# A change to a kernel

A Trainium2 kernel in raw Bass. Each change is traced through the code before it is run; then its result is given, and at the end why.

## The inputs

From the reference program:

~~~python
D_MODEL = 1024
BATCH = 1
SEQ = 512
DEPTH = 2
N_MIXERS = 2
SB_HEADS = 16
SB_HEAD_DIM = D_MODEL // SB_HEADS
Q_BLOCK = 128
HG_EXPAND = 128
HG_HEADS = D_MODEL // HG_EXPAND
HG_KEY_DIM = HG_EXPAND
HG_VAL_DIM = D_MODEL // HG_HEADS
HG_CHUNK = 64
D_FF = 4 * D_MODEL
N_SB = (DEPTH + N_MIXERS - 1) // N_MIXERS
N_HG = DEPTH // N_MIXERS
EPS = 1e-6
CHUNK = 64
CONV_K = 4
GLA_HEADS = 4
GLA_DK = 64
GLA_DV = 128
GLA_QK = GLA_HEADS * GLA_DK
GLA_WIDTH = GLA_HEADS * GLA_DV
GLA_GATE_RANK = 16
GLA_GATE_TEMP = 16.0
DIFF_HEADS = 4
DIFF_DH = 64
DIFF_DV = 2 * DIFF_DH
DIFF_QK = DIFF_HEADS * 2 * DIFF_DH
DIFF_WIDTH = DIFF_HEADS * DIFF_DV
MIX_WIDTH = GLA_WIDTH + DIFF_WIDTH
GLA_CONV_WIDTH = 2 * GLA_QK + GLA_WIDTH
SPLIT_SIZES = (GLA_QK, GLA_QK, GLA_WIDTH, GLA_GATE_RANK, GLA_WIDTH,
               DIFF_QK, DIFF_QK, DIFF_WIDTH, DIFF_WIDTH)
IN_WIDTH = 2 * GLA_QK + 2 * GLA_WIDTH + GLA_GATE_RANK + 2 * DIFF_QK + 2 * DIFF_WIDTH
_drawn_inputs = setup_inputs
def setup_inputs(seed=0):
    out = dict(first_inputs(seed))
    for name, value in second_inputs(seed + 1).items():
        if name != "x":
            out[name + "_2"] = value
    return out
def setup_inputs(seed=0):
    import zlib
    import numpy as np
    out = dict(_drawn_inputs(seed))
    spreads = {}
    factors = {'norm_gains': 2.988,
     'sb_q_gain': 8.0,
     'sb_k_gain': 8.0,
     'hg_norm_gain': 8.0,
     'b_ada_2': 3.701,
     'norm_g_2': 8.0,
     'w_gk_2': 3.286,
     'b_gk_2': 8.0,
     'gla_norm_g_2': 8.0,
     'qn_g_2': 8.0,
     'kn_g_2': 8.0,
     'lam_q1_2': 8.0,
     'lam_k1_2': 8.0,
     'lam_q2_2': 6.952,
     'lam_k2_2': 8.0,
     'diff_norm_g_2': 8.0}
    for name, (base, spread) in spreads.items():
        noise = np.random.default_rng([zlib.crc32(name.encode()), seed]).standard_normal(out[name].shape)
        drawn = base * np.exp(spread * noise) if base else spread * noise
        out[name] = __import__('jax').numpy.asarray(drawn.astype(out[name].dtype))
    for name, factor in factors.items():
        out[name] = (out[name] * factor).astype(out[name].dtype)
    return out
~~~

## The kernel

This version passes the check below. Parts that the changes do not touch are left out, as marked.

~~~python
import math
from contextlib import ExitStack
import numpy as np
import concourse.bass as bass
from concourse import mybir
P = 128
SEQ = 512
D_MODEL = 1024
KT = D_MODEL // P
ST = SEQ // P
D_FF = 4 * D_MODEL
FH = D_FF // 2 // P
# ... lines 13 to 16 left out
DH = 64
PAIRS = D_MODEL // P
HG_HEADS = D_MODEL // P
CHUNK = 64
NCH = SEQ // CHUNK
DIFF_HEADS = 4
GLA_PAIRS = 2
GATE_RANK = 16
MOD_TILES = 3 * KT
# ... lines 26 to 32 left out
T_ATT = 0
T_ATT_O = T_ATT + 3 * PAIRS
T_MLP0 = T_ATT_O + KT
T_HG = T_MLP0 + 2 * (FH + 2 * KT)
T_HG_O = T_HG + 4 * HG_HEADS
T_MLP1 = T_HG_O + KT
T_B2 = T_MLP1 + 2 * (FH + 2 * KT)
B2_TILES = 1 + 6 * GLA_PAIRS + 4 * DIFF_HEADS + KT
T_END = T_B2 + 2 * B2_TILES
RAW = 4
# ... lines 43 to 52 stand in the diff
N_MATS = M_KEEP + ST
# ... lines 54 to 68 left out
class At:
    def __init__(self, rep, j=None, body=0):
        if isinstance(j, int):
            rep, j = rep + j * body, None
        self.rep, self.j, self.body = rep, j, body
    def __add__(self, k):
        return At(self.rep + k, self.j, self.body)
    def of(self, mul, add=0):
        v = self.rep * mul + add
        return v if self.j is None else self.j * (self.body * mul) + v
    @property
    def v(self):
        return self.of(1)
    def map(self, mul, add=0):
        return At(self.rep * mul + add, self.j, self.body * mul)
def build_program(nc, stream, ada_w, x_in, vecs_in, mats_in, lvmask_in, wgk_in, y_out):
    with ExitStack() as ctx:
# ... lines 86 to 92 left out
        h_hi = sb("h_hi", [P, KT, SEQ], F32R)
        h_lo = sb("h_lo", [P, KT, SEQ], F32R)
        raw = sb("raw", [P, RAW, KT, P], F32)
        w_hi = sb("w_hi", [P, 2, KT, P], F32R)
        w_lo = sb("w_lo", [P, 2, KT, P], F32R)
        a_hi0 = sb("a_hi0", [P, KT, SEQ], F32R)
        a_lo0 = sb("a_lo0", [P, KT, SEQ], F32R)
# ... lines 100 to 102 left out
        mod = sb("mod", [P, 2, MOD_TILES], F32)
        small = sb("small", [P, 32], F32)
        sml = sb("sml", [P, 64], F32)
        acc = sb("acc", [P, SEQ], F32)
        wgk = sb("wgk", [GATE_RANK, 2, 2 * P], F32)
        scr = sb("scr", [P, 17, SEQ], F32)
        with nc.sbuf_tensor("a_hi1", [P, KT, SEQ], F32R) as a_hi1, nc.sbuf_tensor("a_lo1", [P, KT, SEQ], F32R) as a_lo1:
            pass
        scr2 = sb("scr2", [P, 16, SEQ], F32)
# ... lines 112 to 115 left out
        ps_g = [psum(f"ps_g{i}", [P, SEQ]) for i in range(2)]
        ps_zt = ctx.enter_context(nc.psum_tensor("ps_zt", [P, 4, SEQ], F32))
        ps_z, ps_t = [ps_zt[:, i] for i in range(3)], ps_zt[:, 3]
        ps_o = psum("ps_o", [P, SEQ])
# ... lines 120 to 123 left out
        whi_ready = sem("whi_ready")
        wlo_ready = sem("wlo_ready")
        tile_used = sem("tile_used")
        x_ready = sem("x_ready")
        xsq_ready = sem("xsq_ready")
        acc_ready = sem("acc_ready")
        acc_zero = sem("acc_zero")
        nstat_ready = sem("nstat_ready")
        nln_done = sem("nln_done")
        nrstd_ready = sem("nrstd_ready")
        h_tmp = sem("h_tmp")
        scaled = sem("scaled")
        hhi_ready = sem("hhi_ready")
        h_ready = sem("h_ready")
# ... lines 138 to 141 left out
        def ev(name):
            if name not in s:
                s[name] = sem(name)
            return s[name]
        def vec(name, k=0):
            return vecs[:, VC[name] + k:VC[name] + k + 1]
        def raw_slot(t):
            return t.rep % (RAW - 1) if t.rep < T_ATT_O else (t.rep - T_ATT_O) % RAW
# ... lines 150 to 157 left out
        def split_hi(act, t):
            act.wait_ge(raw_in[raw_slot(t)], raw_count(t))
            if t.rep >= 2:
                act.wait_ge(tile_used, t.of(1, -1))
# ... lines 162 to 172 stand in the diff
                pe.wait_ge(*free)
            bank = ps_g[o % 2]
            for n, (k, kk) in enumerate(kts):
                if waits is not None:
                    waits(pe, k, 0)
                nc.tensor.matmul(bank[:], w_hi[:, t.rep % 2, kk], rhs(k)[0], start=(first and n == 0), stop=False)
            for k, kk in kts:
                if waits is not None:
                    waits(pe, k, 1)
                nc.tensor.matmul(bank[:], w_hi[:, t.rep % 2, kk], rhs(k)[1], start=False, stop=False)
            pe.wait_ge(wlo_ready, t.of(1, 1))
            for n, (k, kk) in enumerate(kts):
                ins = nc.tensor.matmul(bank[:], w_lo[:, t.rep % 2, kk], rhs(k)[0], start=False,
# ... lines 186 to 204 stand in the diff
            return a_hi(k), a_lo(k)
        ALL = [(k, k) for k in range(KT)]
# ... lines 207 to 217 stand in the diff
            act.activation(rstd_x, ps_s[:], ACT.Ln, bias=small[:, 0:1], scale=1.0 / D_MODEL).then_inc(nln_done, 1)
            act.wait_ge(nln_done, n + 1)
            act.activation(rstd_x, rstd_x, ACT.Exp, scale=power).then_inc(nrstd_ready, 1)
# ... lines 221 to 224 left out
        rstd_x = scr[:, 16]
        tmp_x = [scr[:, 14], scr[:, 15]]
        def norm_pe(pe, n):
            pe.wait_ge(mats_in_sem, 16)
            pe.wait_ge(acc_ready, KT * (n + 1))
# ... lines 230 to 258 stand in the diff
        def resid_dve(dve, t, d, r, q, gate=None, squares=True, down=False, nxt=None):
            dve.wait_ge(tile_used, t.of(1, 1))
            xd, bank = x[:, d.v], ps_g[(d if down else t).rep % 2][:]
            if down:
                dve.wait_ge(x_ready, r.v)
                nc.vector.tensor_tensor(tmp_x[0], bank, rstd_x, ALU.mult).then_inc(scaled, 1)
                dve.wait_ge(scaled, r.of(1, 1 - (KT if r.rep < 3 * KT else 2 * KT)))
                nc.vector.tensor_tensor(xd, tmp_x[0], xd, ALU.add).then_inc(x_ready, 1)
            elif gate is None:
                nc.vector.tensor_tensor(xd, bank, xd, ALU.add).then_inc(x_ready, 1)
            else:
                nc.vector.scalar_tensor_tensor(xd, bank, gate(d), xd, ALU.mult, ALU.add).then_inc(x_ready, 1)
            if nxt:
                early_lo(dve, nxt[0], d.v, nxt[1])
            if squares:
                sum_dve(dve, q)
# ... lines 275 to 278 left out
        def square_act(act, d, r, q, nxt=None):
# ... lines 280 to 336 left out
        class LogSig:
            def __init__(self, name, buf):
                self.buf = buf
                self.abs_ready, self.exp_done = sem(name + "_abs_ready"), sem(name + "_exp_done")
                self.ln_ready, self.ready = sem(name + "_ln_ready"), sem(name + "_ready")
            def dve_abs(self, dve, n, src):
                if n.rep:
                    dve.wait_ge(self.ready, n.v)
                absolute(self.buf, src).then_inc(self.abs_ready, 1)
            def act(self, act, n):
                act.wait_ge(self.abs_ready, n.of(1, 1))
                act.activation(self.buf, self.buf, ACT.Exp, scale=-1.0).then_inc(self.exp_done, 1)
                act.wait_ge(self.exp_done, n.of(1, 1))
                act.activation(self.buf, self.buf, ACT.Ln, bias=1.0).then_inc(self.ln_ready, 1)
            def dve_min(self, dve, n, src, dst):
                dve.wait_ge(self.ln_ready, n.of(1, 1))
                return nc.vector.scalar_tensor_tensor(dst, src, 0.0, self.buf, ALU.min,
                                                      ALU.subtract).then_inc(self.ready, 1)
# ... lines 355 to 359 left out
        Z_SIDE = [0, 1, 1, 0]
# ... lines 361 to 364 left out
        qk_ready, z_ready, abs_ready, e_done, l_ready = (ev("qk_ready"), ev("z_ready"), ev("abs_ready"),
                                                         ev("e_done"), ev("l_ready"))
        sp_ready, sum_ready, arg_ready, wexp_ready = ev("sp_ready"), ev("sum_ready"), ev("arg_ready"), ev("wexp_ready")
        wt_turned, wt_first, wt_second, pv_ready = ev("wt_turned"), ev("wt_first"), ev("wt_second"), ev("pv_ready")
        ohi_ready, olo_ready = ev("ohi_ready"), ev("olo_ready")
        def unit(a, j, add=0):
# ... lines 371 to 558 left out
        def pipelined(eng, step, n):
# ... lines 560 to 565 left out
            step(eng, None, At(n - 1), At(n - 2))
            step(eng, None, None, At(n - 1))
# ... lines 568 to 578 stand in the diff
                    split_hi(act, t + 2)
                if squares:
                    square_act(act, d, r, q, nxt)
            out_steps(act, step, T, R, Q)
# ... lines 583 to 590 stand in the diff
        ada_in = [sem(f"ada_in{i}") for i in range(ADA)]
        ada_mul, ada_part = ev("ada_mul"), ev("ada_part")
# ... lines 593 to 653 left out
        def ffn_act(act, m, T, n, R, Q, nxt=None):
# ... lines 655 to 698 left out
        def ffn_dve(dve, m, T, n, R, Q, nxt=None):
# ... lines 700 to 746 left out
        hpv_ready, hot_ready, hog_ready, hohi_ready, holo_ready, hzero = (
            ev("hpv_ready"), ev("hot_ready"), ev("hog_ready"), ev("hohi_ready"), ev("holo_ready"), ev("hzero"))
        ORDER_HG = [NL - 1] + list(range(NL - 1))
        EXP_HG = [0, 1, 2, 3, 7, 4, 5, 6]
# ... lines 751 to 982 left out
        def hg_sel_dve(dve, a, n):
# ... lines 984 to 989 left out
            dst, src, mask = blocks(sd_b, P), blocks(ps_z[n % 3][:], P), lvmask[:, ORDER_HG[n]]
            shape = [P, ST, P]
            if n:
                w = LEVELS[ORDER_HG[n]]
                dst, src = (v.rearrange("p i (b n) -> p i b n", n=2 * w)[:, :, :, w:2 * w] for v in (dst, src))
                mask, shape = blocks(mask, 2 * w)[:, :, w:2 * w], [P, ST, P // (2 * w), w]
            nc.vector.copy_predicated(dst, mask.unsqueeze(1).to_broadcast(shape), src).then_inc(hsel_done, 1)
        def hg_dve(dve, g, a, b):
            if a:
# ... lines 999 to 1010 stand in the diff
                dve.wait_ge(holo_ready, b.v)
                nc.vector.scalar_tensor_tensor(ot_b, ps_o[:], vec("hgg"), hrstd_b, ALU.mult,
                                               ALU.mult).then_inc(hot_ready, 1)
# ... lines 1014 to 1019 left out
            if b:
                dve.wait_ge(hohi_ready, b.of(1, 1))
                nc.vector.tensor_tensor(a_lo0[:, b.v], ot_b, a_hi0[:, b.v].bitcast(F32),
                                        ALU.subtract).then_inc(holo_ready, 1)
            if g: hg_front_dve(dve, g, 1, 0)
# ... lines 1025 to 1030 stand in the diff
            if g: hg_front_dve(dve, g, 2, 0)
# ... lines 1032 to 1037 stand in the diff
                hg_sel_dve(dve, a, 6)
            if g: hg_q_dve(dve, g)
            if a: hg_sel_dve(dve, a, 7)
        def hg_d_pool(pool, a, l):
            b, c, d = bb[a.rep % 2], cc[a.rep % 2], d_b[l % 2]
            pool.wait_ge(hc_ready, a.of(1, 1))
            pool.wait_ge(hkp_ready, exp_n(a, PREV_HG[l]) if l >= 2 else a.of(8))
            if l == 7:
                n = SEQ // P - 1
                nc.gpsimd.tensor_tensor(blocks(d[:, 0:n * P], P), blocks(c[:, 0:n * P], P),
                                        b[:, P - 1:n * P:P].unsqueeze(2).to_broadcast([P, n, P]),
                                        ALU.subtract).then_inc(hdk_ready, 1)
                return
            w = LEVELS[l]
            b, c, d = blocks(b, 2 * w), blocks(c, 2 * w), blocks(d, 2 * w)
            ref = b[:, :, w - 1:w].to_broadcast([P, SEQ // (2 * w), w])
# ... lines 1054 to 1072 stand in the diff
        for _c in range(4):
            OWN["gla"].setdefault(2 * _c + 1, []).extend([("taps", _c), ("evac", _c)])
            OWN["gla"].setdefault(2 * _c + 2, []).append(("ln", _c))
            OWN["gla"].setdefault(2 * _c + 3, []).append(("evac2", _c))
# ... lines 1077 to 1082 stand in the diff
            OWN["gla"].setdefault(2 * _c + (3 if _c == 4 else 2), []).insert(0 if _c == 4 else 3, ("evac3", _c))
# ... lines 1084 to 1093 left out
                                   8: [("pv",), ("square", "o")], 9: [("stat", "o")], 10: [("olo", "o")]}}
# ... lines 1095 to 1124 stand in the diff
                before = it
            return steps
        STEPS = schedule()
# ... lines 1128 to 1134 stand in the diff
            return l * len(SWISH) + SWISH.index((c, it)) + 1
        def item_n(it, l, per=1):
            return (l * (GLA_PAIRS if it[0] == "gla" else DIFF_HEADS) + it[1]) * per
        def parity(it):
            return ITEMS.index(it) % 2
        res = [[scr[:, 6 * i + k] for k in range(6)] for i in range(2)]
        cv_b, bls_b, gx_b, glr_b = [scr[:, 12], scr[:, 13]], scr[:, 14], scr[:, 15], scr[:, 16]
        gb_b = [scr2[:, 0], scr2[:, 1]]
        bsq_b, brstd_b, bot_b, bvT_b = (scr2[:, 2 + i] for i in range(4))
        dec_b, ktok_b, vtok_b = scr2[:, 6], scr2[:, 7], [scr2[:, 8], scr2[:, 9]]
        st_b = scr2[:, 10:12].rearrange("p a s -> p (a s)")
# ... lines 1146 to 1151 stand in the diff
                                                                ev("cv_done"), ev("dv_ready"))
        glr_ready, gate_ready, gx_ready, gb_ready = ev("glr_ready"), ev("gate_ready"), ev("gx_ready"), ev("gb_ready")
# ... lines 1154 to 1160 left out
        bog_ready, bohi_ready, bolo_ready = ev("bog_ready"), ev("bohi_ready"), ev("bolo_ready")
        N_BACK = 2 * GLA_PAIRS + DIFF_HEADS
# ... lines 1163 to 1172 stand in the diff
            h, c = divmod(tile - FIRST_TILE["diff", 0], 4)
            if c < 2:
                return bstd_used, nth(STATS, ("qk"[c], ("diff", h)), l).v + 1
            if c == 2:
                return dv_ready, item_n(("diff", h), l) + 1
            return bres_ready, swish_n(c, ("diff", h), l)
        def stat_src(name, it, l):
# ... lines 1180 to 1182 left out
            return (ps_z[2] if name == 1 else ps_o), M_ONES, P
# ... lines 1184 to 1199 stand in the diff
                    pe.wait_ge(glr_ready, l + 1)
                    pe.wait_ge(late_in, 32)
                    nc.tensor.matmul(ps_z[p][:], wgk[:, l, P * p:P * p + P], glr_b[0:GATE_RANK], start=True,
                                     stop=True).then_inc(gate_ready, 1)
# ... lines 1204 to 1210 stand in the diff
# ... lines 1211 to 1230 left out
                elif s[0] == "update":
                    pe.wait_ge(b_turn.done, nth(TURNS, ("k", it), l).v + 1)
                    for c in range(NCH):
                        r = slice(CHUNK * (c % 2), CHUNK * (c % 2) + CHUNK)
                        for m in range(2):
                            ins = nc.tensor.matmul(
# ... lines 1237 to 1240 left out
                    ins.then_inc(gu_ready, 1)
# ... lines 1242 to 1247 stand in the diff
                        cs = slice(CHUNK * c, CHUNK * c + CHUNK)
                        for m in range(2):
                            r = slice(DH * m, DH * m + DH)
                            ins = nc.tensor.matmul((ps_o if m == 0 else ps_z[2])[:, cs], st_b[r, P * c:P * c + P],
# ... lines 1252 to 1270 left out
                elif s[0] == "pv":
                    pe.wait_ge(dat_ready, (item_n(it, l) + 1) * ST)
                    pe.wait_ge(bog_ready, out_n(it, 0, l))
                    for i in range(ST):
                        ins = nc.tensor.matmul(ps_o[:, P * i:SEQ], res[parity(it)][2][:, P * i:P * i + P],
                                               at_b[:, i, P * i:SEQ], start=(i == 0), stop=(i == ST - 1))
                    ins.then_inc(dpv_ready, 1)
        def b2_act(act, l):
# ... lines 1279 to 1291 stand in the diff
                    p = s[1]
# ... lines 1293 to 1304 stand in the diff
                    b_ls.act(act, nth(SILUS, s[1:], l))
                elif s[0] == "exp":
                    act.wait_ge(b_ls.ready, nth(SILUS, s[1:], l).v + 1)
                    dst = res[parity(it)][s[1]]
# ... lines 1309 to 1329 left out
                elif s[0] == "stat":
                    n = nth(STATS, s[1:], l)
                    b_unit.width = stat_src(s[1], it, l)[2]
                    b_unit.act_rstd(act, n, bstd_used, n.v)
# ... lines 1334 to 1340 stand in the diff
                    act.wait_ge(gs_ready, item_n(it, l) * NCH)
                    act.activation(sml[:, 0:NCH], gb_b[it[1]][:, CHUNK - 1:SEQ:CHUNK], ACT.Exp,
                                   scale=1.0 / 16).then_inc(gdec_end, 1)
# ... lines 1344 to 1354 left out
        def b2_silu_dve(dve, l, c, it, src):
            dve.wait_ge(bexp_ready, swish_n(c, it, l))
            dst = res[parity(it)][c]
            scale = float(DH) ** -0.5 if it[0] == "gla" and c == 0 else 1.0
            nc.vector.scalar_tensor_tensor(dst, dst, scale, src, ALU.mult, ALU.mult).then_inc(bres_ready, 1)
        def b2_dve(dve, l):
# ... lines 1361 to 1374 stand in the diff
                                                     ALU.mult, ALU.add).then_inc(gb_ready, 1)
                elif s[0] == "taps":
                    c, bank = s[1], ps_g[(T + FIRST_TILE[it] + s[1]) % 2]
# ... lines 1378 to 1396 left out
                elif s[0] == "stat":
# ... lines 1398 to 1407 left out
                    gain = vec(f"gla_g{l}") if it[0] == "gla" else small[:, 5 + l:6 + l]
                    dve.wait_ge(bolo_ready, k)
                    nc.vector.scalar_tensor_tensor(bot_b, src[:], gain, brstd_b, ALU.mult,
                                                   ALU.mult).then_inc(bstd_used, 1)
                    dve.wait_ge(bstd_used, n + 1)
                    z = res[parity(it)][4 + m] if it[0] == "gla" else res[parity(it)][3]
                    nc.vector.tensor_tensor(bot_b, bot_b, z, ALU.mult).then_inc(bog_ready, 1)
# ... lines 1415 to 1421 stand in the diff
                    b_turn.dve(dve, nth(TURNS, s[1:], l), dst)
                elif s[0] == "decay2":
                    dve.wait_ge(gdec_exp, item_n(it, l) + 1)
                    dve.wait_ge(bres_ready, swish_n(1, it, l))
# ... lines 1426 to 1471 left out
                                          ).then_inc(dat_ready, 1)
# ... lines 1473 to 1481 stand in the diff
                    split_lo(pool, At(T + B2_TILES - KT + 1))
                elif s[0] == "decay":
# ... lines 1484 to 1487 left out
                    nc.gpsimd.tensor_tensor(blocks(dec_b, CHUNK), g,
                                            g[:, :, CHUNK - 1:CHUNK].to_broadcast([P, NCH, CHUNK]),
                                            ALU.subtract).then_inc(gdec_ready, 1)
# ... lines 1491 to 1496 stand in the diff
                sp.dma_start(raw[:, k], stream[k].rearrange("p (k f) -> p k f", f=P)).then_inc(raw_in[k], 16)
# ... lines 1498 to 1518 left out
            for k in range(KT):
                sp.wait_ge(x_ready, UPDATES - KT + k + 1)
                sp.dma_start(y_out[k], x[:, k]).then_inc(y_done, 16)
            sp.wait_ge(y_done, 16 * KT)
# ... lines 1523 to 1538 stand in the diff
            prologue_act(act)
# ... lines 1540 to 1547 left out
            out_act(act, T_ATT_O, 0, KT, nxt=(1, GAIN[1]))
# ... lines 1549 to 1560 stand in the diff
            nc.vector.memset(small[:, 0:1], EPS).then_inc(matr_ready, 1)
            dve.wait_ge(vecs_in_sem, 16)
            nc.vector.tensor_scalar(small[:, 1:2], vec("kg"), float(DH) ** -0.5, None, ALU.mult).then_inc(matr_ready, 1)
# ... lines 1564 to 1595 left out
# ... lines 1596 to 1609 stand in the diff
            pipelined(pool, att_pool, PAIRS)
# ... lines 1611 to 1617 stand in the diff
                out_pool(pool, T_B2 + l * B2_TILES + B2_TILES - KT, l == 1)
# ... lines 1619 to 1624 left out
        for half in range(2):
# ... lines 1626 to 1679 left out
~~~

## The check

Each version is built for the chip and then run in the instruction-level simulator with its race detector on. The run must end, and the outputs must be finite and agree with the reference within bounds. A version can fail by a data race, a semaphore race, a deadlock, NaN or inf, wrong values, a read of memory that it has not written, or a refusal by the build. The simulator fills memory that was never written with NaN and refuses most reads of bytes that still belong to an earlier tile.

## Change 1, to the kernel above

~~~diff
--- before.py
+++ after.py
@@ -43,10 +43,11 @@
 ADA = 3
 UPDATES = 8 * KT
 GLA_Q, GLA_K, GLA_V, GLA_R, GLA_Z, DIFF_Q, DIFF_K, DIFF_V, DIFF_Z = 0, 256, 512, 1024, 1040, 1552, 2064, 2576, 3088
-B2_COLUMNS = [GLA_R]
+B2_COLUMNS = [GLA_Z, GLA_Z + P, GLA_R]
 for _p in range(GLA_PAIRS):
-    B2_COLUMNS += [GLA_Q + P * _p, GLA_K + P * _p, GLA_V + 2 * P * _p, GLA_V + 2 * P * _p + P, GLA_Z + 2 * P * _p,
-                   GLA_Z + 2 * P * _p + P]
+    B2_COLUMNS += [GLA_Q + P * _p, GLA_K + P * _p, GLA_V + 2 * P * _p, GLA_V + 2 * P * _p + P]
+    if _p:
+        B2_COLUMNS += [GLA_Z + 2 * P * _p, GLA_Z + 2 * P * _p + P]
 for _h in range(DIFF_HEADS):
     B2_COLUMNS += [m + P * _h for m in (DIFF_Q, DIFF_K, DIFF_V, DIFF_Z)]
 M_ONES, M_HEADS, M_ID, M_KEEP = range(4)
@@ -162,11 +163,17 @@
             nc.scalar.activation(w_hi[:, t.rep % 2], raw[:, raw_slot(t)], ACT.Copy).then_inc(whi_ready, 1)
         def split_lo(pool, t):
             pool.wait_ge(whi_ready, t.of(1, 1))
+            pool.wait_ge(wlo_ready, t.v)
             for i in range(0, KT, 2):
                 ks = slice(i, i + 2)
                 ins = nc.gpsimd.tensor_tensor(w_lo[:, t.rep % 2, ks], raw[:, raw_slot(t), ks],
                                               w_hi[:, t.rep % 2, ks].bitcast(F32), ALU.subtract)
             ins.then_inc(wlo_ready, 1)
+        def split_lo_dve(dve, t):
+            dve.wait_ge(whi_ready, t.of(1, 1))
+            dve.wait_ge(wlo_ready, t.v)
+            nc.vector.tensor_tensor(w_lo[:, t.rep % 2], raw[:, raw_slot(t)], w_hi[:, t.rep % 2].bitcast(F32),
+                                    ALU.subtract).then_inc(wlo_ready, 1)
         def gemm(pe, t, o, rhs, kts, first, last, waits=None, free=None):
             pe.wait_ge(whi_ready, t.of(1, 1))
             if free:
@@ -186,19 +193,6 @@
                                        stop=(last and n == len(kts) - 1))
             if kts[-1][1] == KT - 1:
                 ins.then_inc(tile_used, 1)
-        def gemm_two(pe, t, waits):
-            for i, k in ([(i, k) for k in range(KT - 2) for i in range(2)]
-                         + [(i, k) for i in range(2) for k in (KT - 2, KT - 1)]):
-                bank, slot = ps_g[(t.rep + i) % 2], (t.rep + i) % 2
-                pe.wait_ge(whi_ready, t.of(1, i + 1))
-                waits(pe, k, 0)
-                nc.tensor.matmul(bank[:], w_hi[:, slot, k], h_hi[:, k], start=(k == 0), stop=False)
-                pe.wait_ge(wlo_ready, t.of(1, i + 1))
-                nc.tensor.matmul(bank[:], w_lo[:, slot, k], h_hi[:, k], start=False, stop=False)
-                waits(pe, k, 1)
-                ins = nc.tensor.matmul(bank[:], w_hi[:, slot, k], h_lo[:, k], start=False, stop=(k == KT - 1))
-                if k == KT - 1:
-                    ins.then_inc(tile_used, 1)
         def h_rhs(k):
             return h_hi[:, k], h_lo[:, k]
         def a_rhs(k):
@@ -207,11 +201,14 @@
         H1, H2 = ALL[:KT // 2], ALL[KT // 2:]
         def absolute(dst, src):
             return nc.vector.tensor_scalar(dst.bitcast(I32), src.bitcast(I32), 0x7FFFFFFF, None, ALU.bitwise_and)
+        def h_buf(n):
+            return (a_hi0, a_lo0) if n in (5, 6) else (h_hi, h_lo)
         def early_hi(act, n, k, gain):
-            act.activation(h_hi[:, k], x[:, k], ACT.Copy, scale=gain(k)).then_inc(hhi_ready, 1)
+            act.activation(h_buf(n)[0][:, k], x[:, k], ACT.Copy, scale=gain(k)).then_inc(hhi_ready, 1)
         def early_lo(dve, n, k, gain):
             dve.wait_ge(hhi_ready, KT * n + k + 1)
-            nc.vector.scalar_tensor_tensor(h_lo[:, k], x[:, k], gain(k), h_hi[:, k].bitcast(F32), ALU.mult,
+            hi, lo = h_buf(n)
+            nc.vector.scalar_tensor_tensor(lo[:, k], x[:, k], gain(k), hi[:, k].bitcast(F32), ALU.mult,
                                            ALU.subtract).then_inc(h_ready, 1)
         def rstd_act(act, n, power=-0.5):
             act.wait_ge(nstat_ready, n + 1)
@@ -230,29 +227,20 @@
             if n:
                 pe.wait_ge(nln_done, n)
             nc.tensor.matmul(ps_s[:], mats[:, M_ONES], acc[:], start=True, stop=True).then_inc(nstat_ready, 1)
-        def norm_act(act, n, shift):
-            rstd_act(act, n)
-            for k in range(KT):
-                act.wait_ge(h_tmp, KT * (n - 4) + k + 1)
-                act.activation(h_hi[:, k], tmp_x[k % 2], ACT.Identity, bias=shift(k)).then_inc(hhi_ready, 1)
-        def norm_dve(dve, n, gain, shift, tiles_before):
-            dve.wait_ge(nrstd_ready, n + 1)
-            nc.vector.memset(acc[:], 0.0).then_inc(acc_zero, 1)
-            dve.wait_ge(tile_used, tiles_before)
-            for k in range(KT):
-                if k >= 2:
-                    lo_part(dve, n, k - 2, shift)
-                dve.wait_ge(h_ready, KT * n + max(k - 1, 0))
-                nc.vector.scalar_tensor_tensor(tmp_x[k % 2], x[:, k], gain(k), rstd_x, ALU.mult,
-                                               ALU.mult).then_inc(h_tmp, 1)
-            lo_part(dve, n, KT - 2, shift)
-            lo_part(dve, n, KT - 1, shift)
-            dve.wait_ge(acc_zero, n + 2)
-        def lo_part(dve, n, k, shift):
+        def norm_lo(dve, l, k):
+            n = 5 + 2 * l
+            hi, lo = h_buf(n)
             dve.wait_ge(hhi_ready, KT * n + k + 1)
-            hi = h_hi[:, k].bitcast(F32)
-            nc.vector.scalar_tensor_tensor(h_lo[:, k], tmp_x[k % 2], shift(k), hi, ALU.add,
+            nc.vector.scalar_tensor_tensor(lo[:, k], tmp_x[k % 2], mod[:, l, k:k + 1], hi[:, k].bitcast(F32), ALU.add,
                                            ALU.subtract).then_inc(h_ready, 1)
+        def norm_tmp(dve, l, k):
+            dve.wait_ge(h_ready, KT * (5 + 2 * l) + max(k - 1, 0))
+            nc.vector.scalar_tensor_tensor(tmp_x[k % 2], x[:, k], mod[:, l, KT + k:KT + k + 1], rstd_x, ALU.mult,
+                                           ALU.mult).then_inc(h_tmp, 1)
+        def norm_hi(act, l, k):
+            act.wait_ge(h_tmp, KT * l + k + 1)
+            act.activation(h_buf(5 + 2 * l)[0][:, k], tmp_x[k % 2], ACT.Identity,
+                           bias=mod[:, l, k:k + 1]).then_inc(hhi_ready, 1)
         def h_waits(n):
             return lambda pe, k, term: pe.wait_ge(h_ready if term else hhi_ready, KT * n + k + 1)
         xsq = [scr[:, 12], scr[:, 13]]
@@ -568,11 +556,11 @@
         def out_steps(eng, step, T, R, Q):
             for d in range(KT):
                 step(At(T + d), At(d), At(R + d), At(Q + d))
-        def out_begun_pe(pe, T, R, ready, kts):
+        def out_begun_pe(pe, T, R, ready, kts, rhs):
             for d in range(2):
-                gemm(pe, At(T + d), T + d, a_rhs, kts, False, True, ready)
+                gemm(pe, At(T + d), T + d, rhs, kts, False, True, ready)
             for d in range(2, KT):
-                gemm(pe, At(T + d), T + d, a_rhs, ALL, True, True, None, (x_ready, R + d - 1))
+                gemm(pe, At(T + d), T + d, rhs, ALL, True, True, None, (x_ready, R + d - 1))
         def out_act(act, T, R, Q, squares=True, last=False, nxt=None):
             def step(t, d, r, q):
                 if d.rep + 2 <= (KT - 1 if last else KT):
@@ -583,8 +571,12 @@
         def out_pool(pool, T, last=False):
             for d in range(KT - 2 if last else KT - 1):
                 split_lo(pool, At(T + d + 2))
-        def out_dve(dve, T, R, Q, gate=None, squares=True, nxt=None):
-            out_steps(dve, lambda t, d, r, q: resid_dve(dve, t, d, r, q, gate, squares, False, nxt), T, R, Q)
+        def out_dve(dve, T, R, Q, gate=None, squares=True, nxt=None, low=False):
+            def step(t, d, r, q):
+                resid_dve(dve, t, d, r, q, gate, squares, False, nxt)
+                if low and d.rep < KT - 1:
+                    split_lo_dve(dve, t + 2)
+            out_steps(dve, step, T, R, Q)
         r_b = [scr[:, 8], scr[:, 9]]
         s_b = [scr[:, 10], scr[:, 11]]
         relu_done, asq_ready, ahi_ready, a_ready = ev("relu_done"), ev("asq_ready"), ev("ahi_ready"), ev("a_ready")
@@ -999,12 +991,15 @@
                 hg_front_dve(dve, a, 3, 0)
                 hg_qk_dve(dve, a, 0)
                 hg_qk_dve(dve, a, 1)
+            if g: split_lo_dve(dve, g.map(4, T_HG) + 1)
+            elif a: split_lo_dve(dve, At(T_HG_O + 1))
             if g: hg_front_dve(dve, g, 0, 0)
             if a:
                 hg_front_dve(dve, a, 3, 1)
                 hg_sel_dve(dve, a, 0)
                 hg_sel_dve(dve, a, 1)
                 hg_qk_dve(dve, a, 2)
+            if g: split_lo_dve(dve, g.map(4, T_HG) + 2)
             if g: hg_front_dve(dve, g, 0, 1)
             if b:
                 dve.wait_ge(h_unit.rstd_ready, b.of(1, 1))
@@ -1025,6 +1020,8 @@
             if a:
                 hg_sel_dve(dve, a, 3)
                 hg_qk_dve(dve, a, 4)
+            if g: split_lo_dve(dve, g.map(4, T_HG) + 3)
+            if a:
                 hg_qk_dve(dve, a, 7)
                 hg_sel_dve(dve, a, 4)
             if g: hg_front_dve(dve, g, 1, 1)
@@ -1032,6 +1029,7 @@
             if a:
                 hg_qk_dve(dve, a, 5)
                 hg_sel_dve(dve, a, 5)
+            if g: split_lo_dve(dve, g.map(4, T_HG) + 4)
             if g: hg_front_dve(dve, g, 2, 1)
             if a:
                 hg_qk_dve(dve, a, 6)
@@ -1054,19 +1052,11 @@
             nc.gpsimd.tensor_tensor(d[:, :, w:2 * w], b[:, :, w:2 * w], ref, ALU.subtract).then_inc(hd_ready, 1)
             nc.gpsimd.tensor_tensor(d[:, :, 0:w], c[:, :, 0:w], ref, ALU.subtract).then_inc(hdk_ready, 1)
         def hg_pool(pool, g, a, b):
-            t = g.map(4, T_HG) if g else None
-            if a:
-                hg_d_pool(pool, a, 0)
-                hg_d_pool(pool, a, 1)
-            if g: split_lo(pool, t + 1)
-            elif a: split_lo(pool, At(T_HG_O + 1))
-            for i, l in enumerate([(2, 3, 7), (4, 5), (6,)]):
-                if a:
-                    for k in l:
-                        hg_d_pool(pool, a, k)
-                if g: split_lo(pool, t + (i + 2))
+            for l in EXP_HG:
+                if a: hg_d_pool(pool, a, l)
         ITEMS = [("gla", p) for p in range(GLA_PAIRS)] + [("diff", h) for h in range(DIFF_HEADS)]
-        FIRST_TILE = {it: 1 + 6 * it[1] if it[0] == "gla" else 1 + 6 * GLA_PAIRS + 4 * it[1] for it in ITEMS}
+        FIRST_TILE = {it: 3 + 4 * it[1] if it[0] == "gla" else 1 + 6 * GLA_PAIRS + 4 * it[1] for it in ITEMS}
+        R_TILE = 2
         OWN = {"gla": {}, "diff": {1: [("evac", 0)], 2: [("stat", "q")], 3: [("evac", 1)], 4: [("stat", "k")],
                                    5: [("evac", 2)], 6: [("turn", "v")], 7: [("evac", 3)],
                                    8: [("ln", 3), ("evac2", 3), ("exp", 3)], 9: [("evac3", 3)]}}
@@ -1077,6 +1067,11 @@
             OWN["gla"][2 * _c + 4] = [("exp", _c), ("evac3", _c)]
         for _i in (1, 3, 5, 7, 9):
             OWN["gla"][_i].sort(key=lambda s: ("taps", "evac2", "evac").index(s[0]))
+        OWN["gla0"] = {i: list(OWN["gla"][i]) for i in OWN["gla"]}
+        for _i, _z in ((5, 0), (9, 1)):
+            for _k, _s in enumerate([("zlog", _z), ("zmin", _z), ("zexp", _z)]):
+                OWN["gla0"].setdefault(_i + _k, []).append(_s)
+            OWN["gla0"].setdefault(_i + 3, []).append(("evac3", 4 + _z))
         for _c in range(4, 6):
             OWN["gla"].setdefault(2 * _c + 1, []).append(("evac", _c))
             OWN["gla"].setdefault(2 * _c + 2, []).extend([("ln", _c), ("evac2", _c), ("exp", _c)])
@@ -1095,30 +1090,32 @@
         DRAIN = [[(0, 0, 3)], [(1, 0, 3)], [(0, 3, 5)], [(1, 3, 4)], [(1, 4, 5)], [(0, 5, 6)], [],
                  [], [(1, 5, 6), (0, 6, 7)], [(1, 6, 7)]]
         def schedule():
-            steps = [("gemm_two",), ("gate_in",)]
+            steps = [("start",), ("gate_in",)]
             left = {}
             before = None
             for it in ITEMS + [None]:
-                n = 0 if it is None else (12 if it[0] == "gla" else 8)
-                due = [list(left.get(i, [])) for i in range(16)]
+                first = it == ITEMS[0]
+                n = 0 if it is None else (8 if first else 12 if it[0] == "gla" else 8)
+                due = [list(left.get(i, [])) for i in range(20)]
                 if it:
-                    for i in OWN[it[0]]:
-                        due[i] += [s + (it,) for s in OWN[it[0]][i]]
+                    own = OWN["gla0" if first else it[0]]
+                    for i in own:
+                        due[i] += [s + (it,) for s in own[i]]
                     if it[0] == "gla":
                         due[0].append(("gate", it[1]))
-                        due[1].insert(0, ("gate2", it[1]))
+                        due[2 if first else 1].insert(0, ("gate2", it[1]))
                 if before:
                     back = BACK[before[0], it[0] if it else "diff"]
                     for i in back:
                         due[i] += [s + (before,) for s in back[i]]
                 for half in range(n):
-                    if FIRST_TILE[it] + half // 2 > 1:
+                    if not first or half >= 2:
                         steps.append(("gemm", FIRST_TILE[it] + half // 2, half % 2))
                     steps += due[half]
-                left = {i - n: due[i] for i in range(n, 16) if due[i]}
+                left = {i - n: due[i] for i in range(n, 20) if due[i]}
                 if it is None:
                     steps.append(("split",))
-                    for i in range(16):
+                    for i in range(20):
                         steps += due[i]
                         if i < len(DRAIN):
                             steps += [("out",) + d for d in DRAIN[i]]
@@ -1128,7 +1125,7 @@
         STATS = [s[1:] for s in STEPS if s[0] == "stat"]
         TURNS = [s[1:] for s in STEPS if s[0] == "turn"]
         SWISH = [s[1:] for s in STEPS if s[0] == "evac3"]
-        SILUS = [s if s[0] == "gate" else s[1:] for s in STEPS if s[0] == "gate" or s[1:] in SWISH and s[0] == "evac"]
+        SILUS = [s[1:] for s in STEPS if s[1:] in SWISH and s[0] == "evac"]
         def nth(order, key, l):
             return At(l * len(order) + order.index(key))
         def swish_n(c, it, l):
@@ -1146,6 +1143,12 @@
         at_b = scr2[:, 6:10]
         p_b = [[scr2[:, 10 + 2 * j + m] for m in range(2)] for j in range(2)]
         b_ls, b_turn = LogSig("b_ls", bls_b), Turn("b_turn", ps_t)
+        g_ls, LOGS = LogSig("g_ls", res[1][4]), [s for s in STEPS if s[0] in ("gate", "zlog")]
+        z_b, ws_b = [scr2[:, 14], scr2[:, 15]], sml[:, 61:63]
+        ws_done, ws_ready, z_out = ev("ws_done"), ev("ws_ready"), ev("z_out")
+        def log_of(s, l):
+            g_ls.buf = res[1][4] if s[0] == "gate" else scr2[:, 12 + s[1]]
+            return nth(LOGS, s, l)
         b_unit = Unit("b_unit", M_HEADS, DH, bsq_b, brstd_b)
         cv_first = ev("cv_first")
         bstd_used, bexp_ready, bres_ready, cv_done, dv_ready = (ev("bstd_used"), ev("bexp_ready"), ev("bres_ready"),
@@ -1163,10 +1166,11 @@
         def out_n(it, m, l):
             return l * N_BACK + (2 * it[1] + m if it[0] == "gla" else 2 * GLA_PAIRS + it[1])
         def reader(tile, l):
-            if tile == 0:
-                return glr_ready, l + 1
+            if tile < R_TILE:
+                return z_out, 2 * l + tile + 1
             if tile < FIRST_TILE["diff", 0]:
-                p, c = divmod(tile - 1, 6)
+                p = int(tile >= FIRST_TILE["gla", 1])
+                c = tile - FIRST_TILE["gla", p]
                 if c < 4:
                     return cv_done, (l * GLA_PAIRS + p) * 12 + 3 * c + 3
                 return bres_ready, swish_n(c, ("gla", p), l)
@@ -1184,16 +1188,41 @@
         def conv_tile(c, it):
             return {0: it[1], 1: 2 + it[1], 2: 4 + 2 * it[1], 3: 5 + 2 * it[1]}[c]
         def silu_src(c, it, l):
+            if it == ITEMS[0] and c >= 4:
+                return z_b[c - 4]
             return cv_b[c % 2] if it[0] == "gla" and c < 4 else ps_g[(T_B2 + l * B2_TILES + FIRST_TILE[it] + c) % 2][:]
+        def b2_rhs(n):
+            hi, lo = h_buf(n)
+            return lambda k: (hi[:, k], lo[:, k])
+        def shift_pe(pe, l, i):
+            t = At(T_B2 + l * B2_TILES + i)
+            pe.wait_ge(whi_ready, t.of(1, 1))
+            for k in range(KT):
+                ins = nc.tensor.matmul(ps_o[:, i:i + 1], raw[:, raw_slot(t), k], mod[:, l, k:k + 1], start=(k == 0),
+                                       stop=(k == KT - 1))
+            ins.then_inc(ws_done, 1)
+        def start_pe(pe, l):
+            T, n = T_B2 + l * B2_TILES, 5 + 2 * l
+            first = b2_rhs(n - 1)
+            shift_pe(pe, l, 0)
+            gemm(pe, At(T), T, first, H1, True, False, h_waits(n - 1), (x_ready, (6 + l) * KT - 1))
+            norm_pe(pe, 4 + l)
+            gemm(pe, At(T), T, first, H2, False, True, h_waits(n - 1))
+            shift_pe(pe, l, 1)
+            gemm(pe, At(T + 1), T + 1, first, ALL, True, True, None, (x_ready, (6 + l) * KT))
+            for half in (H1, H2):
+                for i in (2, 3):
+                    gemm(pe, At(T + i), T + i, b2_rhs(n), half, half is H1, half is H2, h_waits(n),
+                         reader(i - 2, l) if half is H1 else None)
         def b2_pe(pe, l):
             T = T_B2 + l * B2_TILES
             for s in STEPS:
                 it = s[-1]
-                if s[0] == "gemm_two":
-                    gemm_two(pe, At(T), h_waits(4 + l))
+                if s[0] == "start":
+                    start_pe(pe, l)
                 elif s[0] == "gemm":
                     tile, half = s[1], s[2]
-                    gemm(pe, At(T + tile), T + tile, h_rhs, H2 if half else H1, not half, bool(half), None,
+                    gemm(pe, At(T + tile), T + tile, b2_rhs(5 + 2 * l), H2 if half else H1, not half, bool(half), None,
                          None if half else reader(tile - 2, l))
                 elif s[0] == "gate":
                     p = s[1]
@@ -1204,7 +1233,7 @@
                 elif s[0] == "out":
                     d, k0, k1 = s[1:]
                     tile = B2_TILES - KT + d
-                    gemm(pe, At(T + tile), T + tile, a_rhs, ALL[k0:k1], k0 == 0, False,
+                    gemm(pe, At(T + tile), T + tile, b2_rhs(4 + 2 * l), ALL[k0:k1], k0 == 0, False,
                          lambda e, k, term: e.wait_ge(bolo_ready, l * N_BACK + k + 1), reader(tile - 2, l) if k0 == 0 else None)
                 elif s[0] == "stat":
                     n = nth(STATS, s[1:], l)
@@ -1242,6 +1271,7 @@
                 elif s[0] == "read":
                     n = item_n(it, l)
                     pe.wait_ge(gs_ready, (n + 1) * NCH)
+                    pe.wait_ge(ws_ready, 2 * l + 2)
                     pe.wait_ge(bog_ready, out_n(it, 0, l))
                     pe.wait_ge(bres_ready, swish_n(0, it, l))
                     for c in range(NCH):
@@ -1279,13 +1309,35 @@
             T = T_B2 + l * B2_TILES
             for s in STEPS:
                 it = s[-1]
-                if s[0] == "gemm_two":
-                    split_hi(act, At(T + 2))
+                if s[0] == "start":
+                    rstd_act(act, 4 + l)
+                    for k in range(KT):
+                        norm_hi(act, l, k)
+                        if k == 1:
+                            split_hi(act, At(T + R_TILE))
+                        elif k == 3:
+                            act.wait_ge(ws_done, 2 * l + 2)
+                            act.activation(ws_b, ps_o[:, 0:2], ACT.Copy).then_inc(ws_ready, 2)
+                        elif k == 5:
+                            split_hi(act, At(T + R_TILE + 1))
+                    split_hi(act, At(T + R_TILE + 2))
                 elif s[0] == "gemm" and s[2] == 0:
                     split_hi(act, At(T + s[1] + 1))
                 elif s[0] == "gate_in":
-                    act.wait_ge(tile_used, T + 1)
-                    act.activation(glr_b[0:GATE_RANK], ps_g[T % 2][0:GATE_RANK], ACT.Copy).then_inc(glr_ready, 1)
+                    act.wait_ge(tile_used, T + R_TILE + 1)
+                    act.activation(glr_b[0:GATE_RANK], ps_g[(T + R_TILE) % 2][0:GATE_RANK], ACT.Copy).then_inc(glr_ready, 1)
+                elif s[0] == "zlog":
+                    n, u, ws = log_of(s, l), z_b[s[1]], ws_b[:, s[1]:s[1] + 1]
+                    act.wait_ge(z_out, 2 * l + s[1] + 1)
+                    act.wait_ge(ws_ready, 2 * l + 2)
+                    act.activation(g_ls.buf, u, ACT.Abs, bias=ws).then_inc(g_ls.abs_ready, 1)
+                    act.wait_ge(g_ls.abs_ready, n.v + 1)
+                    act.activation(u, u, ACT.Identity, bias=ws)
+                    g_ls.act(act, n)
+                elif s[0] == "zexp":
+                    act.wait_ge(g_ls.ready, log_of(("zlog",) + s[1:], l).v + 1)
+                    dst = res[parity(it)][4 + s[1]]
+                    act.activation(dst, dst, ACT.Exp).then_inc(bexp_ready, 1)
                 elif s[0] == "split":
                     split_hi(act, At(T + B2_TILES - KT + 1))
                 elif s[0] == "gate":
@@ -1293,12 +1345,14 @@
                     act.wait_ge(gate_ready, l * 2 + p + 1)
                     act.wait_ge(gb_ready, (l * 2 + p) * NCH)
                     act.activation(gx_b, ps_z[p][:], ACT.Identity, bias=vec(f"b_gk{l}", p)).then_inc(gx_ready, 1)
-                    b_ls.act(act, nth(SILUS, s, l))
+                    g_ls.act(act, log_of(s, l))
                 elif s[0] == "taps":
                     c = s[1]
                     act.wait_ge(tile_used, T + FIRST_TILE[it] + c + 1)
-                    if swish_n(c, it, l) > 2:
-                        act.wait_ge(bres_ready, swish_n(c, it, l) - 2)
+                    if c >= 2:
+                        act.wait_ge(bres_ready, swish_n(c - 2, it, l))
+                    elif it[1]:
+                        act.wait_ge(bres_ready, swish_n(c + 2, ITEMS[0], l))
                     act.activation(cv_b[c % 2], ps_g[(T + FIRST_TILE[it] + c) % 2][:], ACT.Copy,
                                    scale=vec(f"conv{l}", 3 * KT + conv_tile(c, it))).then_inc(cv_first, 1)
                 elif s[0] == "ln":
@@ -1334,7 +1388,7 @@
                     if s[1] not in ("q", "k"):
                         k = out_n(it, s[1] if it[0] == "gla" else 0, l)
                         act.wait_ge(bog_ready, k + 1)
-                        act.activation(a_hi0[:, k % N_BACK], bot_b, ACT.Copy).then_inc(bohi_ready, 1)
+                        act.activation(h_buf(4 + 2 * l)[0][:, k % N_BACK], bot_b, ACT.Copy).then_inc(bohi_ready, 1)
                 elif s[0] == "decay":
                     act.wait_ge(gdec_ready, item_n(it, l) + 1)
                     act.activation(dec_b, dec_b, ACT.Exp, scale=-1.0 / 16).then_inc(gdec_exp, 1)
@@ -1361,14 +1415,31 @@
             T = T_B2 + l * B2_TILES
             for s in STEPS:
                 it = s[-1]
-                if s[0] == "gate":
-                    p, n = s[1], nth(SILUS, s, l)
+                if s[0] == "start":
+                    dve.wait_ge(nrstd_ready, 5 + l)
+                    nc.vector.memset(acc[:], 0.0).then_inc(acc_zero, 1)
+                    dve.wait_ge(tile_used, T)
+                    for k in range(KT):
+                        if k >= 2:
+                            norm_lo(dve, l, k - 2)
+                        norm_tmp(dve, l, k)
+                        if k in (3, 6):
+                            i = k // 4
+                            dve.wait_ge(tile_used, T + i + 1)
+                            nc.vector.tensor_tensor(z_b[i], ps_g[(T + i) % 2][:], rstd_x, ALU.mult).then_inc(z_out, 1)
+                    norm_lo(dve, l, KT - 2)
+                    norm_lo(dve, l, KT - 1)
+                    dve.wait_ge(acc_zero, 6 + l)
+                elif s[0] == "zmin":
+                    g_ls.dve_min(dve, log_of(("zlog",) + s[1:], l), z_b[s[1]], res[parity(it)][4 + s[1]])
+                elif s[0] == "gate":
+                    p = s[1]
                     dve.wait_ge(gx_ready, l * 2 + p + 1)
-                    b_ls.dve_abs(dve, n, gx_b)
+                    g_ls.dve_abs(dve, log_of(s, l), gx_b)
                 elif s[0] == "gate2":
-                    p, n = s[1], nth(SILUS, ("gate", s[1]), l)
-                    b_ls.dve_min(dve, n, gx_b, gx_b)
-                    dve.wait_ge(b_ls.ready, n.v + 1)
+                    p, n = s[1], log_of(("gate", s[1]), l)
+                    g_ls.dve_min(dve, n, gx_b, gx_b)
+                    dve.wait_ge(g_ls.ready, n.v + 1)
                     for c in range(NCH):
                         cs = slice(CHUNK * c, CHUNK * c + CHUNK)
                         nc.vector.tensor_tensor_scan(gb_b[p][:, cs], mats[:, M_ONES, 0:CHUNK], gx_b[:, cs], 0.0,
@@ -1415,7 +1486,8 @@
                 elif s[0] == "olo":
                     k = out_n(it, s[1] if it[0] == "gla" else 0, l)
                     dve.wait_ge(bohi_ready, k + 1)
-                    nc.vector.tensor_tensor(a_lo0[:, k % N_BACK], bot_b, a_hi0[:, k % N_BACK].bitcast(F32),
+                    hi, lo = h_buf(4 + 2 * l)
+                    nc.vector.tensor_tensor(lo[:, k % N_BACK], bot_b, hi[:, k % N_BACK].bitcast(F32),
                                             ALU.subtract).then_inc(bolo_ready, 1)
                 elif s[0] == "turn":
                     dst = {"k": ktok_b, 0: vtok_b[0], 1: vtok_b[1], "v": res[parity(it)][2]}[s[1]]
@@ -1473,9 +1545,12 @@
         def b2_pool(pool, l):
             T = T_B2 + l * B2_TILES
             for s in STEPS:
-                if s[0] == "gemm_two":
-                    split_lo(pool, At(T + 1))
-                    split_lo(pool, At(T + 2))
+                if s[0] == "start":
+                    for i in range(2):
+                        pool.wait_ge(ws_done, 2 * l + i + 1)
+                        split_lo(pool, At(T + i + 1))
+                    split_lo(pool, At(T + R_TILE + 1))
+                    split_lo(pool, At(T + R_TILE + 2))
                 elif s[0] == "gemm" and s[2] == 0:
                     split_lo(pool, At(T + s[1] + 1))
                 elif s[0] == "split":
@@ -1491,6 +1566,8 @@
         block = ctx.enter_context(nc.Block())
         GAIN = [lambda d, name=name: vecs[:, bass.ds(d + VC[name], 1)] if not isinstance(d, int) else vec(name, d)
                 for name in ("ng00", "ng01", "ng10", "ng11")]
+        GAIN += [lambda d, l=l: mod[:, l, bass.ds(d + KT, 1)] if not isinstance(d, int) else mod[:, l, KT + d:KT + d + 1]
+                 for l in range(2)]
         @block.sync
         def _(sp):
             def weights_in(k):
@@ -1523,16 +1600,16 @@
         @block.tensor
         def _(pe):
             pipelined(pe, att_pe, PAIRS)
-            out_begun_pe(pe, T_ATT_O, 0, lambda e, k, term: e.wait_ge(olo_ready, PAIRS), ALL[KT - 1:])
+            out_begun_pe(pe, T_ATT_O, 0, lambda e, k, term: e.wait_ge(olo_ready, PAIRS), ALL[KT - 1:], a_rhs)
             ffn_pe(pe, 0, T_MLP0, 1, KT, 2 * KT)
             pipelined(pe, hg_pe, HG_HEADS)
-            out_begun_pe(pe, T_HG_O, 3 * KT, lambda e, k, term: e.wait_ge(holo_ready, k + 1), ALL[KT - 1:])
+            out_begun_pe(pe, T_HG_O, 3 * KT, lambda e, k, term: e.wait_ge(holo_ready, k + 1), ALL[KT - 1:], a_rhs)
             ffn_pe(pe, 1, T_MLP1, 3, 4 * KT, 4 * KT)
             for l in range(2):
-                norm_pe(pe, 4 + l)
                 b2_pe(pe, l)
                 out_begun_pe(pe, T_B2 + l * B2_TILES + B2_TILES - KT, (6 + l) * KT,
-                             lambda e, k, term: e.wait_ge(bolo_ready, (l + 1) * N_BACK), ALL[KT - 1:])
+                             lambda e, k, term: e.wait_ge(bolo_ready, (l + 1) * N_BACK), ALL[KT - 1:],
+                             b2_rhs(4 + 2 * l))
         @block.scalar
         def _(act):
             act.preload_act_table_set(EXP_LN)
@@ -1549,12 +1626,12 @@
             ffn_act(act, 0, T_MLP0, 1, KT, 2 * KT, (2, GAIN[2]))
             pipelined(act, hg_act, HG_HEADS)
             out_act(act, T_HG_O, 3 * KT, 3 * KT, nxt=(3, GAIN[3]))
-            ffn_act(act, 1, T_MLP1, 3, 4 * KT, 4 * KT)
+            ffn_act(act, 1, T_MLP1, 3, 4 * KT, 4 * KT, (4, GAIN[4]))
             for l in range(2):
                 split_hi(act, At(T_B2 + l * B2_TILES + 1))
-                norm_act(act, 4 + l, lambda k: mod[:, l, k:k + 1])
                 b2_act(act, l)
-                out_act(act, T_B2 + l * B2_TILES + B2_TILES - KT, (6 + l) * KT, (5 + l) * KT, l == 0, l == 1)
+                out_act(act, T_B2 + l * B2_TILES + B2_TILES - KT, (6 + l) * KT, (5 + l) * KT, l == 0, l == 1,
+                        None if l else (6, GAIN[5]))
         @block.vector
         def _(dve):
             nc.vector.memset(acc[:], 0.0).then_inc(acc_zero, 1)
@@ -1596,14 +1673,13 @@
             nc.vector.memset(scr2[:, 4:9], 0.0).then_inc(hzero, 1)
             dve.wait_ge(hzero, 1)
             pipelined(dve, hg_dve, HG_HEADS)
-            out_dve(dve, T_HG_O, 3 * KT, 3 * KT, nxt=(3, GAIN[3]))
-            ffn_dve(dve, 1, T_MLP1, 3, 4 * KT, 4 * KT)
+            out_dve(dve, T_HG_O, 3 * KT, 3 * KT, nxt=(3, GAIN[3]), low=True)
+            ffn_dve(dve, 1, T_MLP1, 3, 4 * KT, 4 * KT, (4, GAIN[4]))
             for l in range(2):
-                norm_dve(dve, 4 + l, lambda k: mod[:, l, KT + k:KT + k + 1], lambda k: mod[:, l, k:k + 1],
-                         T_B2 + l * B2_TILES)
                 b2_dve(dve, l)
                 out_dve(dve, T_B2 + l * B2_TILES + B2_TILES - KT, (6 + l) * KT, (5 + l) * KT,
-                        lambda d: mod[:, l, bass.ds(d.of(1, 2 * KT), 1)], l == 0)
+                        lambda d: mod[:, l, bass.ds(d.of(1, 2 * KT), 1)], l == 0,
+                        None if l else (6, GAIN[5]))
         @block.gpsimd
         def _(pool):
             split_lo(pool, At(0))
@@ -1611,7 +1687,6 @@
             out_pool(pool, T_ATT_O)
             ffn_pool(pool, 0, T_MLP0, 1, KT, 2 * KT)
             pipelined(pool, hg_pool, HG_HEADS)
-            out_pool(pool, T_HG_O)
             ffn_pool(pool, 1, T_MLP1, 3, 4 * KT, 4 * KT)
             for l in range(2):
                 b2_pool(pool, l)
~~~

### Trace

1. Hunks in order.
 - B2_COLUMNS: Z tiles of gla pair 0 move to tiles 0 and 1, R to tile 2.
 - split_lo gains `wlo_ready >= t`; split_lo_dve is new (DVE writes w_lo, increments wlo_ready).
 - gemm_two is removed. h_buf selects a_hi0/a_lo0 for n in (5, 6), otherwise h_hi/h_lo.
 - norm_act/norm_dve/lo_part become norm_hi, norm_lo, norm_tmp.
 - out_begun_pe gains rhs; out_dve gains low.
 - hg_dve gains the w_lo splits and hg_pool loses them.
 - Schedule: "start", OWN["gla0"], zlog/zmin/zexp, due range 20.
 - g_ls on res[1][4] or scr2[12..13]; z_b on scr2[14..15]; ws_b on sml[61:63].
 - reader, b2_pe, b2_act, b2_dve, b2_pool follow; GAIN gets entries 4 and 5; the main blocks pass nxt.

2. Tile count. B2_COLUMNS: 3, then 4 (tiles 3..6), then 4+2 (tiles 7..12), total 13 = 1+6·2. FIRST_TILE gla0=3, gla1=7, diff0=13. gla0 has n=8 halves: tiles 3..6. `not first or half >= 2` skips tile 3, which start_pe does with i=3. gla1 has 12 halves for tiles 7..12. Consistent.

3. Is wlo_ready counted in order with two writers? split_lo waits `wlo_ready >= t.v`, split_lo_dve the same, and each increments once, so the count equals tile order. In hg_dve, g yields tiles 4g+1..4g+4 and the drain yields T_HG_O+1. With g=7, 4·7+4=32=T_HG_O, so tile T_HG_O is covered. In the drain, g None and a=7: `elif a` gives T_HG_O+1. out_dve with low: d=0..6 gives T+2..T+8, where T+8=T_MLP1. The removed out_pool gave `range(KT - 1)`, the same seven. Closed by that count.

4. Does the w_lo slot get reused safely? split_lo waits whi_ready ≥ t+1; split_hi(t) waits `tile_used, t.of(1, -1)`, so tile t-2 is consumed before w_hi(t), hence before w_lo(t). Closed by split_hi.

5. Could the DVE split in hg_dve deadlock? The split for tile 4g+1 needs w_hi(4g+1), needing tile 4g-1 used, a tile of head g-1. It stands before `hg_front_dve(dve, g, 0, 0)`. Tile 4g+2 needs tile 4g used (part 0 of g): w_lo(4g) is produced at the end of body g-1. The split for 4g+2 comes before hg_front(g,0,1). Tile 4g+3 needs 4g+1 used, whose bank needs the reader of 4g-1 (front 3 of a, earlier). Tile 4g+4 needs 4g+2 used, bank of 4g, read by front(g,0), which is earlier. The ACT placement of split_hi is left out, so its order against DVE waits is not shown.

6. Raw slots. raw_slot(t)=(t-T_ATT_O)%4. shift_pe reads raw of tiles T and T+1 on PE; when may the DMA overwrite it? The pool's split_lo(T+i+1) waits `ws_done >= 2l+i+1` before it raises wlo_ready(T+i+1). The refill of tile T's slot is for T+4. If the refill waits wlo_ready beyond T+1, split_lo(T+1) for i=0 waits ws_done≥2l+1, which does not yet order it if the refill waits wlo_ready ≥ T+1 (tile T's own w_lo). The refill's own lines are left out. shift_pe also reads raw while the DMA must have landed: whi_ready ≥ T+1 implies raw_in by split_hi.

7. That suspicion: with refill gated on w_lo(T) only, tile T's w_lo is written by the earlier phase's pool, and the DMA of T+4 could race with shift_pe(0). Before the change, split_lo's wait list carried no ws_done, and the diff shows no change in weights_in. The diff's pool guard is at T+1 and T+2, one tile later than each read. That guard protects tile T if the refill awaits a count such as T+2, or the prefetch depth is RAW-1 (raw_slot uses RAW-1 elsewhere). The deciding line is left out, so it is not charged.

8. Matmul legality: shift_pe has lhsT raw (F32) and rhs mod (F32), out ps_o[:, i:i+1]. Both are plain fp32, N=1. start on column 1 clears bits for the whole bank on those quadrants, but column 0's group is complete and data remain. Closed: nothing accumulates on column 0 again.

9. Is ps_o free at start? For l=0 its last user is the hg output, long consumed. For l=1 it was pv of l=0, read before `bog_ready`; start_pe(1) follows out_begun_pe, which waited bolo_ready. First later writer is "read", waiting ws_ready ≥ 2l+2, though pv/stat on ps_o come after read for gla0. "stat" q/k belong to diff. ws copy: ACT waits ws_done 2l+2, increment 2. Closed.

10. start order cycle. PE: shift 0, gemm(T) H1 with free (x_ready, (6+l)·KT-1), norm_pe, H2, shift 1, gemm(T+1). ACT: split_hi(T+1) before b2_act, then rstd_act, norm_hi 0, 1, split_hi(T+2) (tile_used ≥ T+1), norm_hi 2, 3, ws copy, 4, 5, split_hi(T+3) (tile_used ≥ T+2). DVE: tmp0, tmp1, lo0, tmp2 (needs h_ready KT·n+1), lo1, tmp3, z_out0 (tile_used T+1), and so on to k=6 z_out1 (tile_used T+2). Tile T+1 needs w_lo(T+1): pool waits ws_done 2l+1, satisfied. PE gemm(T+2) needs whi(T+2), w_lo(T+2) with ws_done 2l+2, and reader z_out 2l+1. Gemm i=3 H1 needs z_out 2l+2 at k=6, whose prior lo4 needs norm_hi 4: available after split_hi(T+2) and ws copy. split_hi(T+3) needs T+2 used: tile_used reaches T+2 when tile T+1 finishes. Last split_hi(T+4) needs T+3 used, gemm i=2 H2, which needs every h_ready, but nothing that ACT does later. No cycle.

11. Sequence numbers: hhi_ready for n=4 is early_hi via ffn_act, then n=5 is norm_hi, n=6 early in out_act of l=0, n=7 norm_hi. norm_lo uses n=5+2l. h_tmp threshold KT·l+k+1 counts norms from 0. The rstd index stays 4+l. Is tmp_x reused safely? norm_tmp k waits h_ready KT·n+k-1, lo k-2 complete, and that implies hi k-2 read. Closed.

12. Buffers. n=4 in h_hi, n=5 in a_hi0, the mix outputs in h_buf(4)=h_hi, n=6 in a_hi0, n=7 in h_hi, outputs in a_hi0. Writing n=5 to a_hi0 needs MLP1's down reads complete: norm_tmp follows `tile_used, T`. Outputs into h_hi need tiles T, T+1 done, long before. n=6 early_hi writes a_hi0 during out of l=0; n=5 reads ended before "out" tiles finish. n=7 writes h_hi, read by out tiles of l=0: DVE waits tile_used ≥ T. Closed.

13. out_dve arguments. The new signature is `out_dve(dve, T, R, Q, gate=None, squares=True, nxt=None, low=False)`. The call passes gate, `l == 0`, and `None if l else (6, GAIN[5])`: nxt. out_act gets `l == 0, l == 1, nxt`: squares, last, nxt. Correct. resid for l=1 gives nothing. early_lo's GAIN[5] takes int d.v. mod[:,1] was computed earlier, by ffn_dve of MLP1; the ordering of mod against ACT's read as scale is left out.

14. Shift math. Tile 0: W·(g·x) times rstd plus W·shift: z=ps·rstd_x + ws. rstd_x is scr[:,16], which is also glr_b; ACT's gate_in writes glr_b after tile_used ≥ T+3. Is z_out1 read before that? Tile T+2's H2 needs all h_ready, whose lo6 follows z_out1 in DVE order, with completion: gemm(T+3) H1 comes between and waits z_out 2l+2, but tile T+2's H2 follows that on PE. Closed.

15. zlog: z_b=scr2[14,15] is p_b[1], scr2[12,13] p_b[1][0..1]: p_b[j]=10+2j, so j=1 is 12,13; 14,15 are beyond. At l=1, diff's prior use of 12,13 ended. `u` Identity in place then g_ls.act; u written by ACT, read by zmin after ln_ready: the Identity completes before Exp/Ln in ACT's strict FIFO, and ln_ready follows it. Abs read u, waited via abs_ready. zexp waits g_ls.ready; silu final waits bexp_ready. Its dst is res[0][4+z]; gate uses res[1][4], owned by item 1's Z, written at evac of tile 11, while gate 1's dve_min occurs at half 1 of gla1. Closed.

16. g_ls.abs_ready indices: LOGS order is STEPS order: gate 0 (half 0), zlog 0 (5), zlog 1 (9, carried to half 1 of gla1), gate 1 (half 0 of gla1). Gate 1 is logged before zlog 1. ACT on zlog 1 increments abs_ready without waiting for gate 1's ACT, but ACT order puts gate 1 first and its act waits abs_ready. zlog increments come after. For gate 1, DVE's dve_abs waits ready ≥ 2, and ready 2 follows zlog 0's whole chain. ready ordering is DVE only. zmin 1 at half 2, gate2 at half 1: matches n=2 then 3. Closed.

17. bres_ready ordering via SWISH: evac3 for 4+z at halves 8 and 12 spill to gla1's 0 and 4. The taps wait for gla1, c=0: `swish_n(2)`, c=1: swish_n(3) of gla0, the last cv_b user; at l=1 gla0 c<2 has no wait, the earlier l long past. Order matches STEPS. SILUS drops the gate and keeps only evac'd entries, excluding (4, gla0) and (5, gla0), which have no evac. b_ls indices consistent.

18. Remaining weight: raw refill in step 6 and ACT split placement in hg are unseen; printed lines show nothing failing. The riskiest new access is the PE read of raw in shift_pe, guarded by `pool.wait_ge(ws_done, 2 * l + i + 1)`. Forecast: the version should pass.

Verdict before the run: it passes the check (chance of passing: 71 in 100).

### Result

The version failed with a data race.

~~~text
RaceCondition: Single-core race (core 0)
READ(scr) without proper synchronization with prior op WRITE(scr) which is DVE instruction #1077, but this READ is only synchronized with DVE instructions through #1075.
Prior Instruction I-14767 : DVE TensorScalarPtr wait:S[bexp_ready]>=3 out=[dt.float32@scr_set+1024:[[8704, 128], [1, 512]]] in=[dt.float32@scr_set+1024:[[8704, 128], [1, 512]], 1, dt.float32@scr_set+6144:[[8704, 128], [1, 512]]] op0=AluOpType.mult reverse0=False op1=AluOpType.mult reverse1=False apply_transpose=False is_tensor_scalar_addr=False is_scalar_tensor_tensor=True is_tensor_tensor_scan=False negate_second_output=False  update:S[bres_ready]++1
Current Instruction I-10852 : ACT Activation wait:S[b_ls_ready]>=3 out=[dt.float32@scr_set+1024:[[8704, 128], [1, 512]]] in=[dt.float32@scr_set+1024:[[8704, 128], [1, 512]], 0, 1, 0] func=ActivationFunctionType.Exp  update:S[bexp_ready]++1
~~~

## Trying a fix

The prior write is the DVE multiply into scr+1024, slot 2, or `res[0][2]`: the silu of part 2 of gla 0, started at `bexp_ready>=3`. The current read is the ACT `Exp` of that slot, waiting `b_ls_ready>=3`, and it should have run first. `OWN["gla0"]` puts `exp` of 0, 1, 2 at halves 4, 6, 8 and `zexp` 0 at half 7, so `zexp` 0 makes the third increment. `SWISH` follows `evac3`: 0, 1, 2 and then 4 at half 8, so `swish_n` gives part 2 the number 3. The added line with `_i + 3` sets this off. Both orders must agree. Putting `evac3` in the half of `zexp` gives 0, 1, 4, 2, 3, 5 in both and keeps each Z pair together. Part 5 has no exponential between its two steps, and the printed gla 1 and diff orders agree.

~~~diff
--- before.py
+++ after.py
@@ -1072,5 +1072,5 @@
             for _k, _s in enumerate([("zlog", _z), ("zmin", _z), ("zexp", _z)]):
                 OWN["gla0"].setdefault(_i + _k, []).append(_s)
-            OWN["gla0"].setdefault(_i + 3, []).append(("evac3", 4 + _z))
+            OWN["gla0"].setdefault(_i + 2, []).append(("evac3", 4 + _z))
         for _c in range(4, 6):
             OWN["gla"].setdefault(2 * _c + 1, []).append(("evac", _c))
~~~

`bexp_ready` 3 now belongs to part 4 and 4 to part 2, for ACT and DVE alike, so neither product can start before its own exponential. DVE reaches `evac3` 4 after `zmin` 0, which is all `zexp` 0 needs from it, so no cycle appears. All waits through `swish_n` are renumbered with `SWISH`. The risk left is a second fault later in the pass, in the reused `ps_o`, `raw`, `scr2` or `sml` bytes, whose other users are partly left out. Chance of passing: 73 in 100.

The patched version passed the check.

The run confirms that moving "evac3" beside its "zexp" ends the race and shows no second fault; the patched version was not run on a chip. It is a cure, since each wait now names its own increment. The whole change stays; DVE meets the wait on `zexp` 0 one half earlier, ahead of part 2's product. Part 5 moved too, though its order was already right. Another place is `zexp` 0 at half 8, behind `exp` 2.

## Why change 1 failed

A wait for at least a count is met by whichever increments come first, so the exponential of the nth "evac3" must be among the first n. Before the change every "evac3" had one "exp" of its own, and the two kinds came in the same order, so `swish_n` named the right increment.

A chip would be harmed: the architecture page of the Trainium skill says that engines synchronize only through semaphores, so DVE could multiply before or during the exponential.

The trace in hindsight. Step 17 went wrong. It closed the swish counts with "Order matches STEPS", but `SWISH` is built from `STEPS`, so that is true by construction. The comparison it needed was with the order in which "exp" and "zexp" raise `bexp_ready`. Step 15's "silu final waits bexp_ready" took the wait for enough without asking which increment meets it.

Step 16 first lists zlog 1 ahead of gate 1 in `LOGS` and then reverses it; the second is right, with zlog 1 at half 1 of the next item. Step 15 first calls `scr2[14]` and `scr2[15]` part of `p_b[1]`, then rightly places them beyond it. The raw-refill question of steps 6 and 7 was not charged; those lines also stand in the patched version, which passed.

To carry over. When a new producer step joins a counting semaphore whose wait values come from the order of a different kind of step, list both orders side by side and check that no wait can be met before its own increment has come.
